# A change to a kernel

A Trainium2 kernel in raw Bass. Each change is traced through the code before it is run; then its result is given, and at the end why.

## The inputs

From the reference program:

~~~python
D_MODEL = 1024
BATCH = 1
SEQ = 256
DEPTH = 1
SSD_INNER = D_MODEL
SSD_HEAD_DIM = 64
SSD_HEADS = SSD_INNER // SSD_HEAD_DIM
SSD_GROUPS = 4
SSD_STATE = 128
SSD_CHUNK = 128
SSD_CONV = 4
SSD_BC = SSD_GROUPS * SSD_STATE
SSD_CONV_CH = SSD_INNER + 2 * SSD_BC
DT_MIN = 0.001
DT_MAX = 0.1
ATT_HEAD_DIM = 64
ATT_HEADS = D_MODEL // 128
ATT_INNER = ATT_HEADS * ATT_HEAD_DIM
Q_BLOCK = 128
N_GROUPS = 4
EXPERTS_PER_GROUP = 4
N_EXPERTS = N_GROUPS * EXPERTS_PER_GROUP
TOP_K = 2
EXPERT_FF = D_MODEL // 2
IN_SIZES = (SSD_INNER, SSD_CONV_CH, SSD_HEADS, ATT_INNER, ATT_INNER, ATT_INNER, ATT_HEADS, D_MODEL, D_MODEL)
N_IN = sum(IN_SIZES)
N_MOD = 6
DEEPNORM_ALPHA = (2 * DEPTH) ** 0.25
DEEPNORM_BETA = (8 * DEPTH) ** -0.25
LN_EPS = 1e-5
DEPTH_2 = 2
HEAD_DIM = 64
ROPE_THETA = 10000.0
NORM_EPS = 1e-6
QUERY_BLOCK = 128
N_MEM = 256
SWA_HEADS = 8
SWA_KV_HEADS = 2
SWA_WINDOW = 128
NSA_HEADS = 8
NSA_KV_GROUPS = 2
NSA_CMP_BLOCK = 32
NSA_CMP_STRIDE = 16
NSA_SEL_BLOCK = 64
def setup_inputs(seed=0):
    out = dict(first_inputs(seed))
    for name, value in second_inputs(seed + 1).items():
        if name != "x":
            out[name + "_2"] = value
    return out
def setup_inputs(seed=0):
    import zlib
    import numpy as np
    out = dict(_drawn_inputs(seed))
    spreads = {}
    factors = {'b_mod': 3.553,
     'conv_b': 5.441,
     'd_skip': 3.688,
     'ssd_norm_w': 4.55,
     'b_router_group': 6.046,
     'b_router_expert': 8.0,
     'swa_sinks_2': 3.651,
     'nsa_pe_k_2': 8.0,
     'mla_q_norm_2': 3.851,
     'norm_xattn_2': 3.464}
    for name, (base, spread) in spreads.items():
        noise = np.random.default_rng([zlib.crc32(name.encode()), seed]).standard_normal(out[name].shape)
        drawn = base * np.exp(spread * noise) if base else spread * noise
        out[name] = jnp.asarray(drawn.astype(out[name].dtype))
    for name, factor in factors.items():
        out[name] = (out[name] * factor).astype(out[name].dtype)
    return out
~~~

## The kernel

This version passes the check below. Parts that the changes do not touch are left out, as marked.

~~~python
from contextlib import ExitStack
import numpy as np
import concourse.bass as bass
from concourse import mybir
F32 = mybir.dt.float32
F32R = mybir.dt.float32r
I32 = mybir.dt.int32
ALU = mybir.AluOpType
ACT = mybir.ActivationFunctionType
AX_X = mybir.AxisListType.X
P = 128
SEQ = 256
TB = SEQ // P
D = 1024
KD = D // P
HALF = 512
LN_EPS = 1e-5
RMS_EPS = 1e-6
MASKED = 1e30
SSD_HEADS, SSD_P, SSD_GROUPS, SSD_N = 16, 64, 4, 128
# ... lines 21 to 28 left out
FF = D // 2
KF = FF // P
# ... lines 31 to 36 left out
HEADS, HD = 8, 64
# ... lines 38 to 49 left out
SLOTS = 3
SLOT = KD * HALF
# ... lines 52 to 54 left out
    def __init__(self, ap, full, free, given=0):
        self.ap, self.full, self.free, self.given = ap, full, free, given
# ... lines 57 to 59 left out
    def turn(self, name, rnd=0):
# ... lines 61 to 68 left out
    def nth(self, part, name, rnd=0):
        return self.start[part] + rnd * self.per[part] + self.uses[part].index(name) + 1
class Steps:
    def __init__(self, eng, sem):
        self.eng, self.sem, self.base, self.n, self.rnd, self.per = eng, sem, 0, 0, 0, 0
    def begin(self, rnd, per):
        self.n, self.rnd, self.per = 0, rnd, per
    def done(self, ins):
        ins.then_inc(self.sem, 1)
        self.n += 1
# ... lines 79 to 83 left out
        self.n, self.rnd, self.per = 0, 0, 0
class Named:
    def __init__(self, sem, **parts):
        self.sem, self.parts, self.start, total = sem, {}, {}, 0
# ... lines 88 to 91 left out
    def at(self, part, name, rnd=0):
# ... lines 93 to 97 left out
FIRST_CHUNKS = (MOD_FIRST + ["dtf"] + [f"xbc{i}" for i in range(4)] + ["q", "k", "v", "z0", "z1", "ga0", "ga1", "mod8", "gs0", "mod9", "att", "gs1",
# ... lines 99 to 101 left out
LAYER_CHUNKS = ([f"in{i}" for i in IN_ORDER] + ["g0", "qb", "kvb", "g1", "g2", "cmp", "g3", "g4", "g5"]
                + ["bra", "brb", "brc", "memk", "out0", "out1", "memv", "xq", "xo"]
                + [f"gu{i}" for i in range(KFF // 2)] + [f"fd{i}" for i in range(6)])
FOX_STEPS = [("fox", pp, qb) for pp in range(2) for qb in range(TB)]
SWA_STEPS = [("swa", pp, qb) for pp in range(2) for qb in range(TB)]
CMP_STEPS = [("cmp", 0, qb) for qb in range(TB)]
SEL_STEPS = [("sel", pp, qb) for pp in range(2) for qb in range(TB)]
WIN_STEPS = [("win", pp, qb) for pp in range(2) for qb in range(TB)]
# ... lines 110 to 116 stand in the diff
def chunk_size(name):
    if name.startswith("in"):
        return KD * (IN_AT[int(name[2:]) + 1] - IN_AT[int(name[2:])])
    return (KFF % KF) * D if name == "fd5" else SLOT
def step_tag(step):
    return f"{step[0]}{step[1]}{step[2]}"
def keys_of(step):
# ... lines 124 to 132 left out
def place_chunks():
    place, at, landed = {}, 0, [0] * SLOTS
    for part, (rounds, names) in PARTS.items():
        per = [0] * SLOTS
        for j, name in enumerate(names):
            per[(at + j) % SLOTS] += 16 * PIECES.get(name, 1) * (name != "unused")
        seen = [0] * SLOTS
        for j, name in enumerate(names):
            s = (at + j) % SLOTS
            seen[s] += 16 * PIECES.get(name, 1) * (name != "unused")
            place[part, name] = (s, landed[s] + seen[s], per[s])
        landed = [a + rounds * b for a, b in zip(landed, per)]
# ... lines 145 to 151 stand in the diff
        def sb(name, shape, dt=F32):
            return ctx.enter_context(nc.sbuf_tensor(name, shape, dt))
        def sem(name):
            return ctx.enter_context(nc.semaphore(name))
        ring_at = -(-nc.sbuf_base // 32) * 32
        ring = sb("ring", [P, SLOTS, SLOT])
# ... lines 158 to 240 left out
        hid_t = view(at + 4 * D, KF, P)
# ... lines 242 to 266 left out
        fox_o, fox_ot = view(at, TB, HALF), view(at + 1024, KF, SEQ)
# ... lines 268 to 279 left out
        gate_t = view(at, TB, 3 * D)
# ... lines 281 to 289 left out
        qt = view(at, 8, SEQ)
        merged = view(at, TB, D)
        at += 2048
        kt = view(at, 8, SEQ)
        kc_t = arena[:, at + 512:at + 512 + 4 * 272].rearrange("p (v g n) -> p v g n", v=2, g=2)
        at += 2048
        o_a, o_b, o_c = (view(at + 1024 * i, TB, HALF) for i in range(3))
        lat_t = view(at + 1024, 5, SEQ)
        at += 3072
        o_t = view(at, KF, SEQ)
# ... lines 300 to 316 left out
        kv_rows = h_rows
        mem_rows = h_rows
        mem_t = view(S_AT, KD, SEQ)
        assert at <= ARENA, at
        QT_AT, LAT_AT = TB * PW + TB * 3 * D + 2816, TB * PW + TB * 3 * D + 2816 + 8192
# ... lines 322 to 325 left out
        high_w = {name: (early_places if name.startswith("in") else late_places)[i % 2] for i, name in enumerate(SPLIT)}
        first_places = view_r("first_w0", S_AT - 2048, SLOT), view_r("first_w1", 0, SLOT)
        high_w.update({name: first_places[i % 2] for i, name in enumerate(FIRST_SPLIT)})
        first_high = view_r("first_high", 6 * D + CONV_TILES * SEQ, KD, SEQ)
        mix_high, mix_low = view_r("mix_high", LAT_AT, KD, SEQ), view_r("mix_low", LAT_AT + KD * SEQ, KD, SEQ)
        ROT_AT, KT_AT = QT_AT - 2816, QT_AT + 2048
        o_low = {"a": view_r("oa_low", LAT_AT - 1024, KF, SEQ), "b": view_r("ob_low", SLOT, KF, SEQ), "c": view_r("oc_low", ROT_AT, KF, SEQ)}
        o_high = {"a": view_r("oa_high", ROT_AT + 1024, KF, SEQ), "b": view_r("ob_high", KT_AT, KF, SEQ), "c": view_r("oc_high", KT_AT + 1024, KF, SEQ)}
        o_low["x"], o_high["x"] = o_low["a"], o_high["a"]
        mg_high, mem_high, hf_high = (view_r(name, v, KD, SEQ) for name, v in (("mg_high", ROT_AT), ("mem_high", KT_AT + 3072), ("hf_high", QT_AT)))
        hx_high, mem_low, h_low = mem_high, view_r("mem_low", S_AT, KD, SEQ), h_t_r
        ff_high, ff_low = view_r("ff_high", KT_AT, KFF, SEQ), view_r("ff_low", TB * PW, KFF, SEQ)
        def bank(name, first, n):
            ap = ctx.enter_context(nc.psum_tensor(f"ps_{name}", [P, n * HALF], F32))
            return Bank(ap, sem(f"{name}_full"), sem(f"{name}_free"))
        G0, G1 = bank("g0", 0, 1), bank("g1", 1, 1)
# ... lines 342 to 348 stand in the diff
                return (S, PT)[MOD_SUMMED.index(i) % 2]
            return G[i // 2 if i < len(MOD_FIRST) else i % 2]
        def mod_cols(i):
            return mod[:, i // 2, i % 2 * HALF:(i % 2 + 1) * HALF]
        def banks_of(part, tag):
            return (S, PT) if part == "layer" and tag in ASIDE else G
        M0, M1, MO, MX = (Bank(b.ap, sem(f"expert_{n}_full"), sem(f"expert_{n}_free"), given)
                          for n, b, given in (("g0", G0, 2), ("g1", G1, 2), ("o", O, 1), ("x", X, 1)))
# ... lines 357 to 382 left out
        norms = ["mix", "qn", "kvn", "mem", "xattn", "ffn"]
        x_ready = Named(sem("x_ready"), mid=(1, ["x"]), layer=(LAYERS, ["ffn"]))
        squares = Named(sem("squares"), first=(1, ["gy"]), layer=(LAYERS, norms), last=(1, ["out"]))
        var_ready = Named(sem("var_ready"), first=(1, ["h", "gy", "ln1", "h2"]), mid=(1, ["ln2"]), layer=(LAYERS, norms), last=(1, ["out"]))
        rstd_ready = Named(sem("rstd_ready"), first=(1, ["h", "gy", "ln1", "h2"]), mid=(1, ["ln2"]), layer=(LAYERS, norms), last=(1, ["out"]))
        gy_ready = sem("gy_ready")
        rows = Named(sem("rows_ready"), first=(1, ["h_left", "h_right", "gy", "mg", "h2"]),
                     layer=(LAYERS, ["mix", "swa", "nsa", "twice", "lat", "mk", "blk", "hcv", "ob", "mem", "merged", "xattn", "ffn"]))
        masked = Named(sem("scores_masked"), first=(1, [step_tag(s) for s in FOX_STEPS]), layer=(LAYERS, [step_tag(s) for s in LAYER_STEPS]))
        probs = Named(sem("probs_ready"), first=(1, [step_tag(s) for s in FOX_STEPS]), layer=(LAYERS, [step_tag(s) for s in LAYER_STEPS]))
# ... lines 393 to 400 left out
        def chunk(eng, part, name, rnd=0):
# ... lines 402 to 408 left out
        def _(pe):
# ... lines 410 to 413 left out
            def begin(part):
                per = LAYER_USES if part == "layer" else {}
# ... lines 416 to 424 left out
            def turn_rows(tag, pieces, rnd=0, size=P, ready={}):
                for r in range(0, len(pieces), 2):
                    if r // 2 in ready:
                        pe.wait_ge(*ready[r // 2])
                    b = (X, O)[r // 2 % 2]
                    claim(b, f"{tag}{r // 2}", rnd)
                    for i, piece in enumerate(pieces[r:r + 2]):
                        for tb in range(TB):
                            ins = pe.transpose(b.ap[0:size, i * SEQ + tb * P:i * SEQ + (tb + 1) * P], piece(tb), ident[:, :])
                    ins.then_inc(b.full, 1)
            def weights(part, name, k, n, rnd=0):
                if name in (SPLIT if part == "layer" else FIRST_SPLIT):
                    return split_chunk(name, k, n, rnd, part)
                return keys(chunk(pe, part, name, rnd), k, n)
# ... lines 439 to 443 left out
            def product_rows(part, name, tag, lhs, w, nk, lo, n, rnd=0, last=True, blocks=range(TB)):
                for tb in blocks:
                    b = banks_of(part, tag)[tb]
                    claim(b, tag, rnd)
                    both = passes(lhs, w)
                    for k in range(nk):
                        for i, (x, a) in enumerate(both):
                            ins = pe.matmul(b.ap[:, 0:n], x[:, k, tb * P:(tb + 1) * P], a[:, k, lo:lo + n],
                                            start=k == 0 and i == 0, stop=k == nk - 1 and i == len(both) - 1)
                    ins.then_inc(b.full, 1)
                if last:
                    used[part, name] = (b, tag)
            def product_turned(part, name, tag, rhs, w, nk, rnd=0):
                for f in range(4):
                    b = G[f // 2]
                    if f % 2 == 0:
                        claim(b, tag, rnd)
                    for k in range(nk):
                        both = passes(w, rhs)
                        for i, (a, x) in enumerate(both):
# ... lines 464 to 467 left out
                used[part, name] = (G1, tag)
            def product_wide(part, name, lhs, rnd=0):
                w = weights(part, name, KF, D, rnd)
# ... lines 471 to 512 left out
            def attention(part, steps, q, kk, v, rnd=0, width=HD, filler=None):
                for step in steps[:2]:
                    score_step(part, step, q, kk(step), rnd)
                for n, step in enumerate(steps):
                    if filler and step in FILLERS:
                        filler(FILLERS[step])
                    turn_probs(part, step, rnd)
                    if n + 2 < len(steps):
                        score_step(part, steps[n + 2], q, kk(steps[n + 2]), rnd)
                    output_step(part, step, v, rnd, width)
# ... lines 523 to 554 left out
            turn_rows("h", [lambda tb, k=k: h_rows[:, tb, k * P:(k + 1) * P] for k in range(KD)],
                      ready={0: (rows.sem, rows.at("first", "h_left")), 2: (rows.sem, rows.at("first", "h_right"))})
# ... lines 557 to 574 left out
            pe.wait_ge(O.free, O.nth("first", step_tag(FOX_STEPS[-1])))
# ... lines 576 to 634 left out
            pe.wait_ge(rows.sem, rows.at("first", "gy"))
# ... lines 636 to 641 left out
            pe.wait_ge(rows.sem, rows.at("first", "mg"))
# ... lines 643 to 649 left out
            pe.wait_ge(rows.sem, rows.at("first", "h2"))
# ... lines 651 to 697 left out
            with pe.Fori(0, n_pairs) as q:
# ... lines 699 to 705 left out
                for e in range(2):
                    lanes = slice(e * SLOT_TOKENS, (e + 1) * SLOT_TOKENS)
                    for kind, b in enumerate((M0, M1)):
# ... lines 709 to 718 left out
                for k in range(KF):
# ... lines 720 to 728 left out
                for e in range(2):
                    wd = keys(pair_weights(4 + e), KF, D)
                    lanes = slice(e * SLOT_TOKENS, (e + 1) * SLOT_TOKENS)
                    for half, y in enumerate((MO, MX)):
                        if e == 0:
                            claim(y, "out", q)
                        for k in range(KF):
                            ins = pe.matmul(y.ap[lanes, :], hid_t[:, k, lanes], wd[:, k, half * HALF:(half + 1) * HALF],
                                            start=k == 0, stop=k == KF - 1)
# ... lines 738 to 747 left out
            with pe.Fori(0, LAYERS) as l:
# ... lines 749 to 751 left out
                pe.wait_ge(rows.sem, rows.at("layer", "mix", l))
                turn_rows("mix", [lambda tb, k=k: h_rows[:, tb, k * P:(k + 1) * P] for k in range(KD)], l)
                turned("layer", "mix", 4, l)
                for i in IN_ORDER:
                    n = IN_AT[i + 1] - IN_AT[i]
                    product_rows("layer", f"in{i}", f"in{i}", (mix_high, mix_low), split_chunk(f"in{i}", KD, n, l), KD, 0, n, l)
                def gate_product(name):
                    product_rows("layer", name, name, h_t, keys(chunk(pe, "layer", name, l), KD, HALF), KD, 0, HALF, l)
                gate_product("g0")
                pe.wait_ge(rows.sem, rows.at("layer", "lat", l))
                turn_rows("lat", [lambda tb, k=k: lat[:, tb, k * P:(k + 1) * P] for k in range(5)], l)
# ... lines 763 to 765 left out
                product_rows("layer", "qb", "qb0", lat_t, w, 3, 0, HALF, l, last=False)
                product_rows("layer", "qb", "qb1", lat_t, w, 3, HALF, n - HALF, l)
                w = keys(chunk(pe, "layer", "kvb", l), 2, D)
                product_rows("layer", "kvb", "kvb0", lat_t[:, 3:5, :], w, 2, 0, HALF, l, last=False)
                product_rows("layer", "kvb", "kvb1", lat_t[:, 3:5, :], w, 2, HALF, HALF, l)
                def pair(src, lo, i):
                    return lambda tb: src[:, tb, lo + i * P:lo + (i + 1) * P]
                pe.wait_ge(rows.sem, rows.at("layer", "twice", l))
                turn_rows("nsc", [pair(kc_twice, 0, i) for i in range(4)], l)
                pe.wait_ge(rows.sem, rows.at("layer", "swa", l))
                turn_rows("swa", [pair(swa_r, 0, i) for i in range(4)] + [lambda tb: swa_r[:, tb, 512:640]], l)
                turned("layer", "swa", 3, l)
                attention("layer", SWA_STEPS, qt, lambda s: kt, lambda s, i, b: proj[:, b, C_AV + HD * (i // 2):C_AV + HD * (i // 2 + 1)], l,
                          filler=gate_product)
                pe.wait_ge(rows.sem, rows.at("layer", "nsa", l))
                turn_rows("nsr", [pair(proj, C_BQ, i) for i in range(4)], l)
                turn_rows("nsq", [pair(nsa_q, 0, i) for i in range(4)]
# ... lines 783 to 786 left out
                pe.wait_ge(rows.sem, rows.at("layer", "blk", l))
# ... lines 788 to 794 left out
                pe.wait_ge(rows.sem, rows.at("layer", "hcv", l))
# ... lines 796 to 802 left out
                for qb in range(TB):
                    tag = f"cmp0{qb}"
                    claim(S, tag, l)
                    for h in range(HEADS):
                        f, pr = divmod(h, 4)
                        ins = pe.matmul(S.ap[:, f * HALF + pr * CMP:f * HALF + (pr + 1) * CMP], qt[f * HD:(f + 1) * HD, pr, qb * P:(qb + 1) * P],
# ... lines 809 to 814 left out
                    pe.wait_ge(probs.sem, probs.at("layer", tag, l))
                    claim(PT, tag, l)
                    pe.transpose(PT.ap[:, 0:P], scores[:, n % 2, 0, 0:P], ident[:, :]).then_inc(PT.full, 1)
                    claim(O, tag, l)
                    pe.wait_ge(PT.free, PT.nth("layer", tag, l))
                    pe.matmul(O.ap[:, :], probs_t[:, 0, 0, :], cmp_v[:, :, :].rearrange("p h d -> p (h d)"), start=True, stop=True)\
                        .then_inc(O.full, 1)
                turned("layer", "nsq", 3, l)
                place_of = {"sel": (0, C_VS), "win": (1, C_VW)}
# ... lines 824 to 840 stand in the diff
                    turned("layer", f"o{name}", 2, l) if name != "c" else turned("layer", "mem", 4, l)
                    product_wide("layer", f"br{name}", (o_high[name], o_low[name]), l)
                product_turned("layer", "memk", "memk", (mem_high, mem_low), split_chunk("memk", KD, HALF, l), KD, l)
                pe.wait_ge(rows.sem, rows.at("layer", "merged", l))
                turn_rows("mg", [lambda tb, k=k: merged[:, tb, k * P:(k + 1) * P] for k in range(KD)], l)
                turned("layer", "mg", 4, l)
                for name in ["out0", "out1"]:
                    product_rows("layer", name, name, (mg_high, h_low), split_chunk(name, KD, HALF, l), KD, 0, HALF, l)
                product_rows("layer", "memv", "memv", (mem_high, mem_low), split_chunk("memv", KD, HALF, l), KD, 0, HALF, l)
                pe.wait_ge(rows.sem, rows.at("layer", "xattn", l))
                turn_rows("hx", [lambda tb, k=k: h_rows[:, tb, k * P:(k + 1) * P] for k in range(KD)], l)
                turned("layer", "hx", 4, l)
                product_turned("layer", "xq", "xq", (hx_high, h_low), split_chunk("xq", KD, HALF, l), KD, l)
                for b in G:
                    pe.wait_ge(b.free, b.nth("layer", "xq", l))
                attention("layer", X_STEPS, qt, lambda s: kt, lambda s, i, b: mem_v[:, b, i * XD:(i + 1) * XD], l, XD)
                pe.wait_ge(O.free, O.nth("layer", step_tag(X_STEPS[-1]), l))
                turn_rows("ox", [lambda tb, k=k: o_a[:, tb, k * P:(k + 1) * P] for k in range(KF)], l)
                turned("layer", "ox", 2, l)
                product_wide("layer", "xo", (o_high["x"], o_low["x"]), l)
                pe.wait_ge(rows.sem, rows.at("layer", "ffn", l))
                turn_rows("hf", [lambda tb, k=k: h_rows[:, tb, k * P:(k + 1) * P] for k in range(KD)], l)
# ... lines 863 to 867 left out
                for c in range(6):
                    w = split_chunk(f"fd{c}", KF if c < 5 else KFF - 20, D, l)
                    for k in range(4 * c, min(4 * c + 4, KFF)):
                        if k % 2 == 0:
                            pe.wait_ge(ff_low_ready, l * (KFF // 2) + k // 2 + 1)
                        for tb, b in enumerate((S, PT)):
                            for half in range(2):
                                for i, (a, x) in enumerate(passes((ff_high, ff_low), w)):
# ... lines 876 to 886 left out
        def _(sync):
            last = [None] * SLOTS
            def sources(part, name, rnd):
# ... lines 890 to 914 left out
                w, lo, n = {"qb": ("mla_w_q_b_2", 0, HEADS * MLA_QK), "kvb": ("mla_w_kv_b_2", 0, D), "bra": ("w_br_a_2", 0, D),
                            "brb": ("w_br_b_2", 0, D), "brc": ("w_br_c_2", 0, D), "out": ("w_out_2", i * HALF, HALF),
                            "memk": ("w_xkv_2", 0, HALF), "memv": ("w_xkv_2", HALF, HALF), "xq": ("w_xq_2", 0, HALF),
# ... lines 918 to 920 left out
            def load(part, name, rnd=0):
                slot, before = PLACE[part, name][0], last[PLACE[part, name][0]]
# ... lines 923 to 932 left out
                elif part == "layer" and name in PAIRED:
                    dst = ring[:, slot, :].rearrange("p (k r f d) -> p k f r d", k=KD, f=2, d=HD)
                    src = pieces[0].rearrange("p k (f r d) -> p k f r d", f=2, d=HD)
                    dsts, pieces = ([v[:, k, f] for k in range(KD) for f in range(2)] for v in (dst, src))
# ... lines 937 to 943 left out
                last[slot] = (part, name, rnd)
# ... lines 945 to 947 left out
            for name, use, rnd in last:
# ... lines 949 to 956 left out
            def load_pair(p, q):
                for j, name in enumerate(PAIR_CHUNKS):
# ... lines 959 to 1029 left out
        def _(act):
# ... lines 1031 to 1039 left out
            for dst, src in ((bias24[:, 0:SSD_HEADS], "dt_bias"), (bias24[:, SSD_HEADS:], "forget_b"), (a_log_b[:, :], "a_log"),
                             (d_skip_b[:, :], "d_skip"), (route_b[:, 0:N_GROUPS], "b_router_group"), (route_b[:, N_GROUPS:], "b_router_expert")):
                act.dma_start(dst, t[src].broadcast_to([P, dst.shape[1]])).then_inc(in_vec, 16)
# ... lines 1043 to 1051 left out
            def take(part, name, dst, func=ACT.Copy, scale=1.0, rnd=0):
                for i, b in enumerate(banks_of(part, name)):
                    d = dst(i)
                    act.wait_ge(b.full, b.nth(part, name, rnd))
                    src = b.ap[:, 0:d.free_size()]
                    if len(d.shape) == 3:
                        src = src.rearrange("p (a n) -> p a n", n=d.shape[2])
                    act.activation(d, src, func, scale=scale).then_inc(b.free, 1)
            def square_rows(part, name, src, junk, rnd=0):
                act.activation(junk(0), src(0), ACT.Square, accum_out=square_sum[:, 0:1])
                act.activation(junk(1), src(1), ACT.Square, accum_out=square_sum[:, 1:2]).then_inc(squares.sem, 1)
# ... lines 1063 to 1069 left out
            def turned_high(tag, tiles, dst, rnd, gains=None):
                for k in range(tiles):
                    b, i = (X, O)[k // 2 % 2], k % 2
                    if i == 0:
                        act.wait_ge(b.full, b.nth("layer", f"{tag}{k // 2}", rnd))
                    if gains is not None:
                        ins = act.activation(dst[:, k, :], b.ap[:, i * SEQ:(i + 1) * SEQ], ACT.Copy, scale=gains[:, k:k + 1])
                    elif i == 1:
                        ins = act.activation(dst[:, k - 1:k + 1, :], b.ap[:, :].rearrange("p (k n) -> p k n", n=SEQ), ACT.Copy)
                    if i == 1:
                        ins.then_inc(x_high.sem, 1)
# ... lines 1081 to 1090 left out
            def attention(part, steps, rnd=0, filler=None, between={}):
                exp_step(part, steps[0], rnd)
                for n, step in enumerate(steps):
                    if n + 1 < len(steps):
                        exp_step(part, steps[n + 1], rnd)
                    if filler and step in FILLERS:
                        filler(FILLERS[step])
                    kb = keys_of(step) // P
                    act.wait_ge(PT.full, PT.nth(part, step_tag(step), rnd))
                    act.activation(probs_t[:, :, 0:kb, :], PT.ap[:, :].rearrange("p (i b n) -> p i b n", i=4, b=2)[:, :, 0:kb, :], ACT.Copy)\
                        .then_inc(PT.free, 1)
                    if n in between:
                        between[n]()
# ... lines 1104 to 1110 left out
            make_high("xbc1", 0, (rows.sem, rows.at("first", "h_right")), part="first")
# ... lines 1112 to 1131 left out
            for i in range(2):
                for tb, b in enumerate(G):
# ... lines 1134 to 1140 left out
            def take_gate_half(name, tb):
                b, i = G[tb], int(name[2:])
                act.wait_ge(b.full, b.nth("first", name))
                act.activation(gate_ssd[:, tb, i * HALF:(i + 1) * HALF], b.ap[:, :], ACT.Tanh, scale=0.5).then_inc(b.free, 1)
            attention("first", FOX_STEPS, filler=lambda half: take_gate_half(*half))
            copy_turned("first", "fox", 2, lambda r: fox_ot[:, 2 * r:2 * r + 2, :])
# ... lines 1147 to 1161 left out
            for i, name in enumerate(["ln1_g", "ln1_b", "ln2_g", "ln2_b"]):
# ... lines 1163 to 1172 left out
            def take_tokens(at_q):
                for j, b in enumerate((MO, MX)):
# ... lines 1175 to 1179 left out
            with act.Fori(0, n_pairs) as q:
# ... lines 1181 to 1185 left out
                for half, b in enumerate((MO, MX)):
                    act.wait_ge(b.full, b.nth("moe", "out", q))
                    act.activation(pair_y[:, 0, half * HALF:(half + 1) * HALF], b.ap[:, :], ACT.Copy).then_inc(b.free, 1)
            with act.Fori(0, LAYERS) as l:
# ... lines 1190 to 1197 left out
                def done(tag):
                    b = banks_of("layer", tag)[1]
                    return b.full, b.nth("layer", tag, l)
                make_high("in1", l, (last_used, l + 1))
                act.wait_ge(x_ready.sem, x_ready.start["layer"] + l)
# ... lines 1203 to 1205 left out
                turned_high("mix", KD, mix_high, l, g_col[:, G_MIX:])
                for at_i, i in enumerate(IN_ORDER):
# ... lines 1208 to 1210 left out
                for b in G:
                    act.wait_ge(b.free, b.nth("layer", "in5", l))
                square_rows("layer", "qn", lambda tb: proj[:, tb, C_QA:C_KV], lambda tb: lat[:, tb, 0:MLA_Q], l)
                act.wait_ge(var_ready.sem, var_ready.at("layer", "qn", l))
                square_rows("layer", "kvn", lambda tb: proj[:, tb, C_KV:C_KR], lambda tb: lat[:, tb, MLA_Q:], l)
                act.activation(branch_g[:, :, :], proj[:, :, C_BG:C_QA], ACT.Tanh, scale=0.5).then_inc(bg_tanhed, 1)
                def take_gate(name):
                    i = int(name[1:])
                    take("layer", name, lambda tb: gate_t[:, tb, i * HALF:(i + 1) * HALF], ACT.Tanh, 0.5, l)
# ... lines 1220 to 1222 left out
                take("layer", "kvb0", lambda tb: kv_rows[:, tb, 0:HALF], rnd=l)
                take("layer", "kvb1", lambda tb: kv_rows[:, tb, HALF:], rnd=l)
                copy_turned("layer", "nsc", 2, lambda r: kc_t[:, r, :, 0:SEQ], l)
                copy_turned("layer", "swa", 3, lambda r: qt[:, 2 * r:2 * r + 2, :] if r < 2 else kt[:, 0:1, :], l)
                attention("layer", SWA_STEPS, l, take_gate)
                copy_turned("layer", "nsr", 2, lambda r: qt[:, 2 * r:2 * r + 2, :], l)
                copy_turned("layer", "nsq", 3, lambda r: qt[:, 4 + 2 * r:6 + 2 * r, :] if r < 2 else kt[:, 0:2, :], l)
# ... lines 1230 to 1234 left out
                    tag = f"cmp0{qb}"
                    n = masked.parts["layer"].index(tag)
                    act.wait_ge(masked.sem, masked.at("layer", tag, l))
                    act.activation(scores[:, n % 2, 0, 0:P], scores[:, n % 2, 0, 0:P], ACT.Exp, scale=-1.0).then_inc(cmp_exp, 1)
                take_gate("g4")
                for qb in range(TB):
# ... lines 1241 to 1252 stand in the diff
                square_rows("layer", "mem", lambda tb: mem_rows[:, tb, :], lambda tb: mem_t[:, :, :].rearrange("p k n -> p (k n)")[:, tb * D:(tb + 1) * D], l)
                turned_high("mem", KD, mem_high, l, g_col[:, G_MEM:])
                make_high("memk", l, done("brb1"))
                make_high("out0", l, done("brc1"))
                take("layer", "memk", lambda j: kt[:, 2 * j:2 * j + 2, :], rnd=l)
                turned_high("mg", KD, mg_high, l)
                make_high("out1", l, done("memk"))
                make_high("memv", l, done("out0"))
                for b in banks_of("layer", "out1"):
                    act.wait_ge(b.free, b.nth("layer", "out1", l))
                square_rows("layer", "xattn", lambda tb: x_rows[:, tb, :], lambda tb: h_rows[:, tb, :], l)
                make_high("xq", l, done("out1"))
                take("layer", "memv", lambda tb: mem_v[:, tb, :], rnd=l)
                turned_high("hx", KD, hx_high, l, g_col[:, G_XATTN:])
                make_high("xo", l, done("memv"))
                take("layer", "xq", lambda j: qt[:, 2 * j:2 * j + 2, :], rnd=l)
                attention("layer", X_STEPS, l)
                make_high("gu0", l, done("xq"))
                turned_high("ox", KF, o_high["x"], l)
                for b in banks_of("layer", "xo1"):
                    act.wait_ge(b.free, b.nth("layer", "xo1", l))
                square_rows("layer", "ffn", lambda tb: x_rows[:, tb, :], lambda tb: h_rows[:, tb, :], l)
                make_high("gu1", l, done("xo1"))
                turned_high("hf", KD, hf_high, l, g_col[:, G_FFN:])
                def hidden_high(c):
                    act.wait_ge(G1.free, G1.nth("layer", f"gu{c}", l))
                    act.activation(ff_high[:, 2 * c:2 * c + 2, :], ff_t[:, 2 * c:2 * c + 2, :], ACT.Copy).then_inc(ff_high_ready, 1)
                for c in range(KFF // 2):
                    act.wait_ge(G0.full, G0.nth("layer", f"gu{c}", l))
                    act.activation(ff_tmp[:, c % 2, :], G0.ap[:, :], ACT.Tanh, scale=0.5).then_inc(gate_tanhed, 1)
# ... lines 1283 to 1289 left out
            square_rows("last", "out", lambda tb: x_rows[:, tb, :], lambda tb: h_rows[:, tb, :])
            act.dma_start(x_gain[:, :], t["norm_final_2"].rearrange("(a n) -> a n", a=1).broadcast_to([P, D])).then_inc(in_ln, 16)
        @block.vector
        def _(dve):
# ... lines 1294 to 1304 left out
            def turned_low(tag, tiles, dst, high, rnd, gains=None, whole=None):
                for k in range(tiles):
                    b, i = (X, O)[k // 2 % 2], k % 2
                    if i == 0:
                        dve.wait_ge(x_high.sem, x_high.at("layer", f"{tag}{k // 2}", rnd))
                        if whole is not None:
                            dve.tensor_tensor(whole[:, k:k + 2, :], b.ap[:, :].rearrange("p (k n) -> p k n", n=SEQ), over(gains[:, k:k + 2], SEQ), ALU.mult)
                    if gains is not None:
                        ins = dve.scalar_tensor_tensor(dst[:, k, :], b.ap[:, i * SEQ:(i + 1) * SEQ], gains[:, k:k + 1],
                                                       high[:, k, :].bitcast(F32), ALU.mult, ALU.subtract)
                    elif i == 1:
                        ins = dve.tensor_tensor(dst[:, k - 1:k + 1, :], b.ap[:, :].rearrange("p (k n) -> p k n", n=SEQ),
                                                high[:, k - 1:k + 1, :].bitcast(F32), ALU.subtract)
                    if i == 1:
                        ins.then_inc(b.free, 1)
            def make_low(name, part="layer", rnd=0):
                n, slot = chunk_size(name), PLACE[part, name][0]
                dve.wait_ge(high_ready.sem, high_ready.at(part, name, rnd))
                dve.tensor_tensor(ring_r[:, slot, 0:n], ring[:, slot, 0:n], high_w[name][:, 0:n].bitcast(F32), ALU.subtract).then_inc(low_ready.sem, 1)
            def rms_rows(part, name, n, eps, src, dst, rnd=0):
                dve.wait_ge(squares.sem, squares.at(part, name, rnd))
                dve.tensor_scalar(var_in[:, :], square_sum[:, :], 1.0 / n, eps, ALU.mult, ALU.add).then_inc(var_ready.sem, 1)
                dve.wait_ge(rstd_ready.sem, rstd_ready.at(part, name, rnd))
                for tb in range(TB):
                    ins = dve.tensor_scalar(dst(tb), src(tb), rstd[:, tb:tb + 1], None, ALU.mult)
                return ins
            def layer_norm(part, name, src, dst):
                for tb in range(TB):
                    for half in range(2):
                        st.done(dve.bn_stats(bn[:, tb, half, :], src[:, tb, half * HALF:(half + 1) * HALF]))
# ... lines 1335 to 1339 left out
            def layer_norm_end(part, name, src, dst):
                dve.wait_ge(rstd_ready.sem, rstd_ready.at(part, name))
                for tb in range(TB):
                    st.done(dve.tensor_scalar(dst[:, tb, :], src[:, tb, :], mean_var[:, tb, 0:1], rstd[:, tb:tb + 1], ALU.subtract, ALU.mult))
# ... lines 1344 to 1348 left out
            def mask_step(part, step, rnd=0):
                kind, pp, qb = step
                tag, nk = step_tag(step), keys_of(step)
                n = masked.parts[part].index(tag)
                scale = {"mla": MLA_QK, "x": XD}.get(kind, HD) ** -0.5
# ... lines 1354 to 1359 left out
                else:
                    m = causal[:, P:SEQ] if qb == 0 else windowed[:, :] if kind == "swa" else causal[:, :]
# ... lines 1362 to 1365 left out
                if kind == "swa":
# ... lines 1367 to 1401 left out
            def attention(part, steps, dst, rnd=0, gate=None, width=HD, end=None, between={}):
                for step in steps[:2]:
                    mask_step(part, step, rnd)
                for n, step in enumerate(steps):
                    if n + 2 < len(steps):
                        mask_step(part, steps[n + 2], rnd)
                    ins = finish_step(part, step, dst(step), rnd, gate(step) if gate else None, width)
                    if ins is not None:
                        if end and n == len(steps) - 1:
                            ins.then_inc(end, 1)
                        else:
                            st.done(ins)
                            st.settle()
                    if n in between:
                        between[n]()
# ... lines 1417 to 1446 left out
            for half, name in enumerate(("h_left", "h_right")):
# ... lines 1448 to 1452 left out
                scale_shift(h_rows[:, :, cols], mod[:, 1, cols], mod[:, 0, cols]).then_inc(rows.sem, 1)
# ... lines 1454 to 1581 left out
            for r in range(4):
# ... lines 1583 to 1585 left out
                src = b.ap[:, :].rearrange("p (h d) -> p h d", d=SSD_P)
                dve.wait_ge(b.full, b.nth("first", f"xs{r}"))
                st.done(dve.tensor_copy(xs[:, tb, hs, :], src))
                dve.tensor_tensor(xdt[:, tb, hs, :], src, over(dt_a[:, 0, tb, hs], SSD_P), ALU.mult).then_inc(b.free, 1)
# ... lines 1590 to 1619 left out
            rms_rows("first", "gy", D, LN_EPS, lambda tb: ssd_y[:, tb, :], lambda tb: ssd_y[:, tb, :]).then_inc(rows.sem, 1)
# ... lines 1621 to 1630 left out
            dve.tensor_tensor(gate_att[:, :, :], gate_att[:, :, :], gate_ssd[:, :, :], ALU.add).then_inc(rows.sem, 1)
# ... lines 1632 to 1658 left out
            scale_shift(h_rows[:, :, :], mod[:, 4, :], mod[:, 3, :]).then_inc(rows.sem, 1)
# ... lines 1660 to 1769 left out
            with dve.Fori(0, LAYERS) as l:
# ... lines 1771 to 1778 left out
                rms_rows("layer", "mix", D, RMS_EPS, lambda tb: x_rows[:, tb, :], lambda tb: h_rows[:, tb, :], l).then_inc(rows.sem, 1)
# ... lines 1780 to 1782 left out
                turned_low("mix", KD, mix_low, mix_high, l, g_col[:, G_MIX:], h_t)
                make_low("in0", rnd=l)
                make_low("in2", rnd=l)
                make_low("in3", rnd=l)
                def rope(pieces, half, cos, sin):
                    at_t, made = 0, []
                    for dst, src, tb in pieces:
                        nh = src.shape[1]
                        tmp = rope_tmp[:, 0, at_t:at_t + nh * 2 * half].rearrange("p (h d) -> p h d", h=nh)
                        at_t += nh * 2 * half
                        st.done(dve.tensor_tensor(tmp[:, :, 0:half], src[:, :, half:], across(sin(tb, 0), nh), ALU.mult))
                        st.done(dve.tensor_tensor(tmp[:, :, half:], src[:, :, 0:half], across(sin(tb, 1), nh), ALU.mult))
                        made.append(tmp)
                    st.settle()
                    for dst, src, tb in pieces:
                        for i in range(2):
                            part = slice(i * half, (i + 1) * half)
                            st.done(dve.tensor_tensor(dst[:, :, part], src[:, :, part], across(cos(tb), src.shape[1]), ALU.mult))
                    st.settle()
                    for (dst, src, tb), tmp in zip(pieces, made):
# ... lines 1803 to 1806 left out
                for b in G:
                    dve.wait_ge(b.free, b.nth("layer", "in0", l))
                rope([(by_head(swa_r[:, tb, :]), by_head(proj[:, tb, 0:C_AV]), tb) for tb in range(TB)], hh, cos64, sin64).then_inc(rows.sem, 1)
                make_low("in4", rnd=l)
                make_low("in5", rnd=l)
                for b in G:
                    dve.wait_ge(b.free, b.nth("layer", "in4", l))
                dve.wait_ge(rows.sem, rows.at("layer", "swa", l))
                rope([(by_head(nsa_q[:, tb, :]), by_head(proj[:, tb, C_BQ:C_KC]), tb) for tb in range(TB)]
                     + [(by_head(nsa_k[:, tb, 0:P]), by_head(proj[:, tb, C_KS:C_VS]), tb) for tb in range(TB)]
                     + [(by_head(nsa_k[:, tb, P:]), by_head(proj[:, tb, C_KW:C_VW]), tb) for tb in range(TB)], hh, cos64, sin64).then_inc(rows.sem, 1)
# ... lines 1818 to 1820 left out
                ins.then_inc(rows.sem, 1)
                st.done(rms_rows("layer", "qn", MLA_Q, RMS_EPS, lambda tb: proj[:, tb, C_QA:C_KV], lambda tb: lat[:, tb, 0:MLA_Q], l))
                rms_rows("layer", "kvn", MLA_KV, RMS_EPS, lambda tb: proj[:, tb, C_KV:C_KR], lambda tb: lat[:, tb, MLA_Q:], l).then_inc(rows.sem, 1)
# ... lines 1824 to 1828 left out
                for b in G:
                    dve.wait_ge(b.free, b.nth("layer", "kvb1", l))
                dve.wait_ge(rows.sem, rows.at("layer", "nsa", l))
# ... lines 1832 to 1838 left out
                for tb in range(TB):
                    k = heads96(mla_k[:, tb, :])
                    st.done(dve.tensor_copy(k[:, :, 0:HD], kv_rows[:, tb, :].rearrange("p (h d) -> p h d", d=P)[:, :, 0:HD]))
# ... lines 1842 to 1844 left out
                ins.then_inc(rows.sem, 1)
                attention("layer", SWA_STEPS, crossed(o_a), l)
# ... lines 1847 to 1849 left out
                for v in range(2):
                    for half in range(2):
                        lanes = slice(HD * half, HD * half + HD)
                        for hi in range(2):
                            src = kc_t[lanes, v, :, 16 * hi:16 * hi + SEQ].rearrange("p g (n j a) -> p j g n a", j=8, a=2)[:, :, :, :, half]
                            pos = g_col[lanes, G_PEK + 16 * v + 8 * hi:G_PEK + 16 * v + 8 * hi + 8]
                            ins = dve.tensor_tensor(cmp_blk[lanes, v, 8 * hi:8 * hi + 8, :].rearrange("p j (g n) -> p j g n", g=2), src,
# ... lines 1857 to 1859 left out
                ins.then_inc(rows.sem, 1)
# ... lines 1861 to 1864 left out
                dve.tensor_copy(cmp_hv[:, :, :, :], cmp_h[:, 3].unsqueeze(2).broadcast_to([HD, 2, HEADS // 2, CMP])).then_inc(rows.sem, 1)
# ... lines 1866 to 1896 left out
                    dve.tensor_tensor(s8, s8, over(rden[:, n % 2, :], CMP), ALU.mult).then_inc(probs.sem, 1)
                for qb in range(TB):
                    dve.wait_ge(O.full, O.nth("layer", f"cmp0{qb}", l))
                    g0 = branch_g[:, qb, :].rearrange("p (h b) -> p h b", b=3)[:, :, 0]
                    dve.tensor_tensor(o_b[:, qb, :].rearrange("p (h d) -> p h d", d=HD), O.ap[:, :].rearrange("p (h d) -> p h d", d=HD),
                                      over(g0, HD), ALU.mult).then_inc(O.free, 1)
                dve.wait_ge(O.free, O.nth("layer", "cmp01", l))
# ... lines 1904 to 1931 stand in the diff
                ins.then_inc(rows.sem, 1)
                make_low("out0", rnd=l)
                turned_low("mg", KD, h_low, mg_high, l)
                make_low("out1", rnd=l)
                for i in range(2):
                    for tb, b in enumerate(banks_of("layer", f"out{i}")):
                        x = x_rows[:, tb, i * HALF:(i + 1) * HALF]
                        dve.wait_ge(b.full, b.nth("layer", f"out{i}", l))
                        dve.scalar_tensor_tensor(x, b.ap[:, 0:HALF], 0.5, x, ALU.mult, ALU.add).then_inc(b.free, 1)
                    if i == 0:
                        make_low("memv", rnd=l)
                rms_rows("layer", "xattn", D, RMS_EPS, lambda tb: x_rows[:, tb, :], lambda tb: h_rows[:, tb, :], l).then_inc(rows.sem, 1)
                make_low("xq", rnd=l)
                turned_low("hx", KD, h_low, hx_high, l, g_col[:, G_XATTN:])
                make_low("xo", rnd=l)
                attention("layer", X_STEPS, lambda s: o_a[:, s[2], :].rearrange("p (i d) -> p i d", d=XD), l, None, XD)
                make_low("gu0", rnd=l)
                turned_low("ox", KF, o_low["x"], o_high["x"], l)
                for half in range(2):
                    for tb, b in enumerate(banks_of("layer", f"xo{half}")):
# ... lines 1952 to 1954 left out
                rms_rows("layer", "ffn", D, RMS_EPS, lambda tb: x_rows[:, tb, :], lambda tb: h_rows[:, tb, :], l).then_inc(rows.sem, 1)
                make_low("gu1", rnd=l)
                turned_low("hf", KD, h_low, hf_high, l, g_col[:, G_FFN:])
# ... lines 1958 to 1961 left out
                for c in range(KFF // 2):
                    dve.wait_ge(gate_tanhed, l * (KFF // 2) + c + 1)
                    dve.scalar_tensor_tensor(ff_tmp[:, 2 + c % 2, :], ff_tmp[:, c % 2, :], 1.0, G0.ap[:, :], ALU.add, ALU.mult).then_inc(G0.free, 1)
                    dve.wait_ge(G1.full, G1.nth("layer", f"gu{c}", l))
                    dve.wait_ge(G0.free, G0.nth("layer", f"gu{c}", l))
                    dve.tensor_tensor(ff_t[:, 2 * c:2 * c + 2, :].rearrange("p k n -> p (k n)"), ff_tmp[:, 2 + c % 2, :], G1.ap[:, :], ALU.mult)\
                        .then_inc(G1.free, 1)
                    make_low(SPLIT[SPLIT.index(f"gu{c}") + 2], rnd=l)
# ... lines 1970 to 1972 left out
                for c in range(2, 6):
                    make_low(f"fd{c}", rnd=l)
                for tb, b in enumerate((S, PT)):
# ... lines 1976 to 1984 left out
            rms_rows("last", "out", D, RMS_EPS, lambda tb: x_rows[:, tb, :], lambda tb: h_rows[:, tb, :]).then_inc(last_rows, 1)
# ... lines 1986 to 2012 left out
~~~

## The check

Each version is built for the chip and then run in the instruction-level simulator with its race detector on. The run must end, and the outputs must be finite and agree with the reference within bounds. A version can fail by a data race, a semaphore race, a deadlock, NaN or inf, wrong values, a read of memory that it has not written, or a refusal by the build. The simulator fills memory that was never written with NaN and refuses most reads of bytes that still belong to an earlier tile.

## Change 1, to the kernel above

~~~diff
--- before.py
+++ after.py
@@ -110,7 +110,7 @@
 MLA_STEPS = [("mla", pp, qb) for pp in range(2) for qb in range(TB)]
 X_STEPS = [("x", 0, qb) for qb in range(TB)]
 LAYER_STEPS = SWA_STEPS + CMP_STEPS + SEL_STEPS + WIN_STEPS + MLA_STEPS + X_STEPS
-FILLERS = {("fox", 0, 0): ("gs0", 0), ("fox", 0, 1): ("gs0", 1), ("swa", 0, 0): "g1", ("sel", 0, 0): "g5"}
+FILLERS = {("fox", 0, 0): ("gs0", 0), ("fox", 0, 1): ("gs0", 1), ("swa", 0, 0): "g1", ("sel", 0, 0): "g5", ("mla", 0, 1): "bra0", ("mla", 1, 0): "bra1"}
 FIRST_SPLIT = [f"xbc{i}" for i in range(4)] + ["q", "k", "v", "z0", "z1", "ga0", "ga1"]
 SPLIT = [f"in{i}" for i in IN_ORDER] + ["bra", "brb", "brc", "memk", "out0", "out1", "memv", "xq", "xo"] + [f"gu{i}" for i in range(KFF // 2)] + [f"fd{i}" for i in range(6)]
 SPLIT_X = [f"{tag}{i}" for tag, n in (("mix", 4), ("oa", 2), ("ob", 2), ("oc", 2), ("mem", 4), ("mg", 4), ("hx", 4), ("ox", 2), ("hf", 4)) for i in range(n)]
@@ -145,7 +145,7 @@
         at += rounds * len(names)
     return place
 PLACE = place_chunks()
-LAYER_USES = {"G0": 34, "G1": 34, "S": 27, "P": 27, "O": 44, "X": 28}
+LAYER_USES = {"G0": 35, "G1": 35, "S": 26, "P": 26, "O": 44, "X": 28}
 LAYER_DVE_STEPS = 132
 def two_blocks(nc, t, out):
     with ExitStack() as ctx, nc.allow_non_contiguous_dma(reason="small vectors turned onto partitions"):
@@ -342,7 +342,7 @@
         S, PT = bank("s", 2, 2), bank("p", 4, 2)
         O, X = bank("o", 6, 1), bank("x", 7, 1)
         G, BANKS = (G0, G1), {"G0": G0, "G1": G1, "S": S, "P": PT, "O": O, "X": X}
-        ASIDE = ("bra1", "brb1", "brc1", "out1", "memv", "xo1")
+        ASIDE = ("brb1", "brc1", "out1", "memv", "xo1")
         MOD_ORDER = range(len(MOD_FIRST))
         def mod_bank(i):
             if i in MOD_SUMMED:
@@ -824,17 +824,23 @@
                 attention("layer", SEL_STEPS + WIN_STEPS, qt[:, 4:8, :], lambda s: kt[:, place_of[s[0]][0]:place_of[s[0]][0] + 1, :],
                           lambda s, i, b: proj[:, b, place_of[s[0]][1] + HD * (i // 2):place_of[s[0]][1] + HD * (i // 2 + 1)], l, filler=gate_product)
                 pe.wait_ge(rows.sem, rows.at("layer", "mk", l))
+                pe.wait_ge(O.free, O.nth("layer", step_tag(SWA_STEPS[-1]), l))
+                turn_rows("oa", [lambda tb, k=k: o_a[:, tb, k * P:(k + 1) * P] for k in range(KF)], l)
                 turn_rows("mq", [lambda tb, h=h: mla_q[:, tb, h * MLA_QK:(h + 1) * MLA_QK] for h in range(HEADS)], l, MLA_QK)
                 turn_rows("mk", [lambda tb, h=h: mla_k[:, tb, h * MLA_QK:(h + 1) * MLA_QK] for h in range(HEADS)], l, MLA_QK)
                 turned("layer", "mk", 4, l)
-                attention("layer", MLA_STEPS, qt, lambda s: kt, lambda s, i, b: kv_rows[:, b, (4 * s[1] + i) * P + HD:(4 * s[1] + i + 1) * P], l)
-                for name, src in (("a", o_a), ("b", o_b), ("c", o_c)):
+                def branch_half(name):
+                    half = int(name[-1])
+                    product_rows("layer", "bra", name, (o_high["a"], o_low["a"]), weights("layer", "bra", KF, D, l), KF, half * HALF, HALF, l, last=half == 1)
+                attention("layer", MLA_STEPS, qt, lambda s: kt, lambda s, i, b: kv_rows[:, b, (4 * s[1] + i) * P + HD:(4 * s[1] + i + 1) * P], l,
+                          filler=branch_half)
+                for name, src in (("b", o_b), ("c", o_c)):
                     if name == "b":
                         pe.wait_ge(rows.sem, rows.at("layer", "ob", l))
                     else:
-                        pe.wait_ge(O.free, O.nth("layer", step_tag((SWA_STEPS if name == "a" else MLA_STEPS)[-1]), l))
+                        pe.wait_ge(O.free, O.nth("layer", step_tag(MLA_STEPS[-1]), l))
                     turn_rows(f"o{name}", [lambda tb, k=k, s=src: s[:, tb, k * P:(k + 1) * P] for k in range(KF)], l)
-                for name in "abc":
+                for name in "bc":
                     if name == "c":
                         pe.wait_ge(rows.sem, rows.at("layer", "mem", l))
                         turn_rows("mem", [lambda tb, k=k: mem_rows[:, tb, k * P:(k + 1) * P] for k in range(KD)], l)
@@ -1241,12 +1247,13 @@
                     act.wait_ge(PT.full, PT.nth("layer", f"cmp0{qb}", l))
                     act.activation(probs_t[:, 0, 0, :], PT.ap[:, 0:P], ACT.Copy).then_inc(PT.free, 1)
                 attention("layer", SEL_STEPS + WIN_STEPS, l, take_gate)
+                turned_high("oa", KF, o_high["a"], l)
                 copy_turned("layer", "mq", 4, lambda r: qt[0:MLA_QK, 2 * r:2 * r + 2, :], l, MLA_QK)
                 copy_turned("layer", "mk", 4, lambda r: kt[0:MLA_QK, 2 * r:2 * r + 2, :], l, MLA_QK)
                 attention("layer", MLA_STEPS, l, between={0: lambda: make_high("bra", l), 2: lambda: make_high("brb", l)})
                 act.wait_ge(O.full, O.nth("layer", step_tag(MLA_STEPS[-1]), l))
                 act.dma_start(mem_rows[:, :, :], t["mem_2"][0].rearrange("(b p) n -> p b n", p=P)).then_inc(in_mem, 16)
-                for name in "abc":
+                for name in "bc":
                     turned_high(f"o{name}", KF, o_high[name], l)
                 make_high("brc", l, done("bra1"))
                 act.wait_ge(in_mem, 16 + l * 16)
@@ -1904,28 +1911,34 @@
                 def branch(i):
                     return lambda s: branch_g[:, s[2], :].rearrange("p (f a r b) -> p f a r b", f=2, a=2, b=3)[:, :, s[1], :, i]
                 attention("layer", SEL_STEPS + WIN_STEPS, crossed(o_b), l, lambda s: branch(1 if s[0] == "sel" else 2)(s), end=rows.sem)
+                turned_low("oa", KF, o_low["a"], o_high["a"], l)
+                def gate_branch(j, half):
+                    name = f"br{'abc'[j]}{half}"
+                    for tb, b in enumerate(banks_of("layer", name)):
+                        g = gate_t[:, tb, j * D + half * HALF:j * D + (half + 1) * HALF]
+                        dve.wait_ge(b.full, b.nth("layer", name, l))
+                        dve.scalar_tensor_tensor(g, g, 1.0, b.ap[:, 0:HALF], ALU.add, ALU.mult).then_inc(b.free, 1)
                 attention("layer", MLA_STEPS, lambda s: o_c[:, s[2], s[1] * SEQ:(s[1] + 1) * SEQ].rearrange("p (i d) -> p i d", d=HD), l,
-                          between={1: lambda: make_low("bra", rnd=l)})
-                for name in "abc":
+                          between={0: lambda: make_low("bra", rnd=l), 1: lambda: gate_branch(0, 0), 2: lambda: gate_branch(0, 1)})
+                for name in "bc":
                     turned_low(f"o{name}", KF, o_low[name], o_high[name], l)
                 make_low("brb", rnd=l)
-                for j, name in enumerate("abc"):
+                make_low("brc", rnd=l)
+                rms_rows("layer", "mem", D, RMS_EPS, lambda tb: mem_rows[:, tb, :], lambda tb: mem_rows[:, tb, :], l).then_inc(rows.sem, 1)
+                for b in G:
+                    dve.wait_ge(b.free, b.nth("layer", "bra1", l))
+                for j in (1, 2):
                     for half in range(2):
-                        for tb, b in enumerate(banks_of("layer", f"br{name}{half}")):
+                        gate_branch(j, half)
+                        for tb, b in enumerate(banks_of("layer", f"br{'abc'[j]}{half}")):
                             m = merged[:, tb, half * HALF:(half + 1) * HALF]
-                            g = gate_t[:, tb, j * D + half * HALF:j * D + (half + 1) * HALF]
-                            dve.wait_ge(b.full, b.nth("layer", f"br{name}{half}", l))
-                            dve.scalar_tensor_tensor(m if j == 0 else g, g, 1.0, b.ap[:, 0:HALF], ALU.add, ALU.mult).then_inc(b.free, 1)
-                            if j:
-                                dve.wait_ge(b.free, b.nth("layer", f"br{name}{half}", l))
-                                ins = dve.tensor_tensor(m, m, g, ALU.add)
-                                if (j, half, tb) != (2, 1, 1):
-                                    st.done(ins)
+                            first, g = (gate_t[:, tb, i * D + half * HALF:i * D + (half + 1) * HALF] for i in (0, j))
+                            dve.wait_ge(b.free, b.nth("layer", f"br{'abc'[j]}{half}", l))
+                            ins = dve.tensor_tensor(m, first if j == 1 else m, g, ALU.add)
+                            if (j, half, tb) != (2, 1, 1):
+                                st.done(ins)
                     if j == 1:
                         st.settle()
-                    if j == 0:
-                        make_low("brc", rnd=l)
-                        rms_rows("layer", "mem", D, RMS_EPS, lambda tb: mem_rows[:, tb, :], lambda tb: mem_rows[:, tb, :], l).then_inc(rows.sem, 1)
                     if j == 1:
                         turned_low("mem", KD, mem_low, mem_high, l, g_col[:, G_MEM:])
                         make_low("memk", rnd=l)
~~~

### Trace

1. Hunks in order.
- `FILLERS` gains `("mla",0,1): "bra0"` and `("mla",1,0): "bra1"`.
- `LAYER_USES` becomes G 35, S and P 26; O 44 and X 28 stay.
- `ASIDE` loses `bra1`, so its banks are G0 and G1.
- PE: `turn_rows("oa")` moves before mq and mk, the two halves of bra run inside MLA attention, and later loops cover b and c.
- ACT: `turned_high("oa")` moves before `copy_turned("mq")`.
- DVE: `turned_low("oa")` moves before MLA. `gate_branch` writes g in place in `gate_t`, bra low moves to between 0, and gating goes to 1 and 2. `make_low("brc")` and rms mem move before branch b's gating. `merged` is first written at j=1.

2. Use counts. bra1 takes one use from S and PT and adds one on G0 and G1: 34→35 and 27→26. The oa turn still takes one X and one O. The constants agree.

3. Does PE read oa before its low half exists? No `turned("layer","oa",2,l)` remains. PE turns oa0 into X and oa1 into O, then mq0 claims X and mq1 claims O. The claim body is unprinted, but its role is to wait for the previous use to be freed. The oa frees come from DVE's `ins.then_inc(b.free, 1)`, which follows the low write, and DVE itself waited on `x_high`. Then `turned("layer", "mk", 4, l)` waits on still later frees. So `o_low["a"]` and `o_high["a"]` are complete before MLA scores, let alone bra0.

4. Does the early oa turn deadlock? PE has issued every SEL/WIN output before it. ACT reaches `turned_high("oa")` after its SEL/WIN attention, and DVE reaches `turned_low` after its own. Neither needs mq. `x_high` order in `SPLIT_X` is mix, oa, ob, oc, mem, which both engines still follow.

5. Which bytes are now written earlier? `QT_AT` is ROT_AT+2816.
- `oa_high` is ROT_AT+1024..2048. `oa_low` is LAT_AT-1024, which is QT_AT+7168..8192.
- qt is QT_AT+0..2048 and kt +2048..4096.
- o_a is +4096..5120, o_b +5120..6144, o_c +6144..7168.
- `oa_low` is exactly `o_t`, so neither piece touches qt, kt or o_c, which MLA uses.

6. Could `mla_q` or `mla_k` be under them, being transposed after oa now? Their views are in left-out lines. DVE fills `mla_k` before its SWA attention, while nsa_q and nsa_k must survive until PE's nsq turn after SWA. The sizes 1280+1024+512 make up the 2816 words of the ROT area if it holds swa_r, nsa_q and nsa_k. A 1536-word `mla_k` would not fit in the remaining 1280. For `mla_q`, and for `oa_low` against both, the printed lines give no placement. They show only `at` standing at `o_t`, whose end is LAT_AT. No overlap is shown.

7. Do the weight places collide? The highs of bra and brb lie in `late_places`, unprinted. In the old order both highs were already written when oa_high and oa_low were made, and bra and brb used them after that, so these places are disjoint. The old order also wrote these highs during MLA. Reversing the writes of high and oa does not change that.

8. MLA schedule by hand, steps 0..3.
- PE: score 0, 1. n=0: probs 0, score 2, output 0. n=1: bra0, probs 1, score 3, output 1. n=2: bra1, probs 2, output 2. n=3: probs 3, output 3.
- ACT: exp 0, exp 1, PT copy 0, then `make_high("bra")`. It needs nothing from bra0.
- DVE: mask 0, 1, mask 2 (score 2 issued), finish 0 (output 0 issued), then low bra. PE at bra0 waits for that, and proceeds.
- DVE n=1: mask 3 needs score 3, after bra0; finish 1 needs output 1; then it gates bra0 and frees G0, G1. PE at bra1 claims both, so it needs exactly those frees.
- DVE n=2: finish 2 needs output 2, after bra1; then it gates bra1.
The ring closes with no cycle. bra's slot is that of g3, three chunks back and already consumed.

9. `weights("layer","bra",...)` is called twice. `split_chunk` is left out; a repeated monotone wait on the same layer value would be harmless, and nothing printed counts calls. `last=half == 1` records `used` with G1 and bra1, so the ring slot cannot be released after bra0. ACT's MLA attention has no filler, so `FILLERS` does not reach `take_gate` with "bra0".

10. Is the bank handover sound? bra0 claims G after the g5 take; bra1 after bra0's frees; brb0 after bra1's. `done("bra1")` now names G1.full. ACT reaches brc's high only after `turned_high("oc")`, so MLA has ended on PE. The matmul increment covers all earlier PE matmuls, since the Trainium skill's TensorE page says they complete in program order. So the bra high place may be reused.

11. DVE after MLA: low ob, oc, brb, brc, rms mem. Can that wait on something behind brb's gating? brc's high waits for G1.full bra1, done. brc takes g5's slot. Squares for mem need only the DMA that ACT issues after the last O.full and `in_mem`. None depends on gating brb. PE may meanwhile fill G with brb0 and S/PT with brb1, then wait for rows mem, which arrives. The rows order ob, mem, merged is kept, and so is low order bra, brb, brc, memk.

12. Same-engine hazards. The Trainium skill's VectorE page warns that a read after write needs a semaphore. `first` in `gate_t` was written by gate_branch(0,0) and (0,1). The added `dve.wait_ge(b.free, b.nth("layer", "bra1", l))` on both G0 and G1 covers both tb; on each bank bra0's increment comes before bra1's. g of branch j is covered by the wait inside the tb loop, also where the bank is S or PT. m at j=2 is covered by `st.settle()` after j=1. Step count: 4 at j=1 and 3 at j=2, seven before and after, so 132 stands.

13. Values and operands. Branch 0 gives (g+1)*bra in `gate_t`, then m = first + g1, then m + g2: the same sum. The g read is tanh data taken by ACT before bra0 claimed G. Each `scalar_tensor_tensor` has one PSUM input, and the SBUF operands span all partitions. `merged` lies over qt and is written only after brb is full, past all MLA scores.

14. Later turns. `mem_high` (QT_AT+5120..7168) covers o_b and o_c, and is written after PE's mem turn, behind the ob and oc turns. `mg_high` covers `oa_high`, and is made after merged. PE waits for mem's frees before brc; DVE gives them at j=1 after gating brb, which PE has already issued. memk's high waits on brb1, full by then.

15. Weighing. No cycle, count error, hazard or value error was found. The riskiest new access is bra0's read of `o_high["a"]` and `o_low["a"]` without its own `turned` wait. It is closed by the mq claims and `turned("layer", "mk", 4, l)`. The residual doubt is the unprinted placement of mla_q and mla_k against `oa_low`. The forecast is a pass.

Verdict before the run: it passes the check (chance of passing: 84 in 100).

### Result

The version passed the check.

## Why change 1 passed

A near version deadlocked:

~~~text
DeadlockException: Deadlock detected!
simulate(): machine quiescent with 10 timeline(s) still parked — deadlock:
  Core 0: DVE waits for ACT, ACT waits for PE, PE waits for DVE.
  The program has branches, so an instruction said to be still to come may never run.
  Core 0: DVE is stuck at I-8643 (TensorScalarPtr, kernel.py:1320): x_high (Sem153) is 10 and must be >= 11. ACT I-6247 (Activation, kernel.py:1082) adds 1 on each pass of its loop, and ACT is stuck in that loop at I-6726; 27 more instructions would add to it.
[cut]
~~~

From that version to this one:

~~~diff
--- before.py
+++ after.py
@@ -1924,4 +1924,8 @@
                     turned_low(f"o{name}", KF, o_low[name], o_high[name], l)
                 make_low("brb", rnd=l)
+                make_low("brc", rnd=l)
+                rms_rows("layer", "mem", D, RMS_EPS, lambda tb: mem_rows[:, tb, :], lambda tb: mem_rows[:, tb, :], l).then_inc(rows.sem, 1)
+                for b in G:
+                    dve.wait_ge(b.free, b.nth("layer", "bra1", l))
                 for j in (1, 2):
                     for half in range(2):
@@ -1936,7 +1940,4 @@
                     if j == 1:
                         st.settle()
-                    if j == 0:
-                        make_low("brc", rnd=l)
-                        rms_rows("layer", "mem", D, RMS_EPS, lambda tb: mem_rows[:, tb, :], lambda tb: mem_rows[:, tb, :], l).then_inc(rows.sem, 1)
                     if j == 1:
                         turned_low("mem", KD, mem_low, mem_high, l, g_col[:, G_MEM:])
~~~

The place most easily broken is the work that used to sit under `if j == 0:`. Branch a now leaves the gating loop, which became `for j in (1, 2):`, so a block left under that test never runs. This version puts `make_low("brc", rnd=l)` and `rms_rows("layer", "mem", ...).then_inc(rows.sem, 1)` ahead of the loop.

In the near version both were dead code. PE, before brc, waits on `rows.at("layer", "mem", l)` ahead of `turn_rows("mem", ...)`. With the increment gone, ACT's `turned_high("mem", ...)` gets no full bank and DVE's `turned_low("mem", ...)` gets no high half. The message fits. `x_high` is 10, which is mix 4 + oa 2 + ob 2 + oc 2, and the 11th is mem0. The cycle is DVE on ACT, ACT on PE, PE on DVE. That PE stood at the mem wait is likely; the cut message does not print it.

The added waits on `b.nth("layer", "bra1", l)` order DVE's in-place `gate_t` writes before its read of `first`. The Trainium skill's VectorE page says a same-engine read after write needs a semaphore. The near version deadlocked with those waits missing, so what their absence alone does is not run. The rule deciding the deadlock comes from the code: each awaited increment must still be reached.

On a chip. No chip run of this version is shown, and a pass in the simulator leaves that open.

The trace in hindsight. The forecast was right. Step 11 decided it: it follows brc's low half and the mem rows ahead of brb's gating and notes that PE waits for "rows mem, which arrives". Step 12 closes the read of `first` with the added wait, and step 8 walks the two new fillers without finding a cycle. Recounted: 1280 + 1024 + 512 = 2816; `oa_low` at LAT_AT-1024 is QT_AT+7168; seven counted steps in the gating loop before and after. Steps 3, 6, 7 and 9 rest partly on left-out lines (claim, the `mla_q` and `mla_k` views, `late_places`, `split_chunk`). The pass settles the placement doubt and the doubled `weights` call for the simulator. Step 15 names the `oa` read as riskiest, while the near version broke at the mem rows.

To carry over. When an iteration is taken out of a loop, look for every block guarded by that iteration's index and check that its semaphore increments are still issued before their waiters. Where a result is now written in place and read later on VectorE, check that a semaphore wait stands between.
